# A change to a kernel

A Trainium2 kernel in raw Bass. Each change is traced through the code before it is run; then its result is given, and at the end why.

## The inputs

From the reference program:

~~~python
D_MODEL = 2048
BATCH = 1
SEQ = 256
DEPTH = 2
N_MIXERS = 2
N_RET_LAYERS = (DEPTH + 1) // 2
N_POOL_LAYERS = DEPTH // 2
EPS = 1e-6
N_RET_HEADS = 8
RET_QK_DIM = D_MODEL
RET_V_DIM = 2 * D_MODEL
RET_HEAD_QK = RET_QK_DIM // N_RET_HEADS
RET_HEAD_V = RET_V_DIM // N_RET_HEADS
RET_GATE_DIM = RET_V_DIM
RET_IN_COLS = 2 * RET_QK_DIM + RET_V_DIM + RET_GATE_DIM
RET_CHUNK = 128
ROPE_BASE = 10000.0
POOL_WIDTH = 2 * D_MODEL
POOL_WINDOWS = (2, 4, 8, 16)
POOL_GROUPS = len(POOL_WINDOWS)
POOL_GROUP_DIM = POOL_WIDTH // POOL_GROUPS
DEPTH_2 = 1
CHUNK = 64
PLE_DIM = 256
DN_HEADS = 16
DN_HEAD_DIM = 128
DN_WIDTH = DN_HEADS * DN_HEAD_DIM
SHORT_CONV = 4
CONV_CH = D_MODEL
CONV_KERNEL = 31
N_BRANCHES = 2
IN_SIZES = (3 * DN_WIDTH,
            DN_WIDTH,
            DN_HEADS,
            DN_HEADS,
            2 * CONV_CH,
            CONV_CH,
            N_BRANCHES * D_MODEL)
IN_COLS = sum(IN_SIZES)
_drawn_inputs = setup_inputs
def setup_inputs(seed=0):
    out = dict(first_inputs(seed))
    for name, value in second_inputs(seed + 1).items():
        if name != "x":
            out[name + "_2"] = value
    return out
def setup_inputs(seed=0):
    import zlib
    import numpy as np
    out = dict(_drawn_inputs(seed))
    spreads = {}
    factors = {'pool_b_grp': 8.0, 'b_gate_2': 8.0, 'b_dw_2': 3.751, 'ln_g_2': 2.978, 'ln_b_2': 8.0}
    for name, (base, spread) in spreads.items():
        noise = np.random.default_rng([zlib.crc32(name.encode()), seed]).standard_normal(out[name].shape)
        drawn = base * np.exp(spread * noise) if base else spread * noise
        out[name] = __import__('jax').numpy.asarray(drawn.astype(out[name].dtype))
    for name, factor in factors.items():
        out[name] = (out[name] * factor).astype(out[name].dtype)
    return out
~~~

## The kernel

This version passes the check below. Parts that the changes do not touch are left out, as marked.

~~~python
from contextlib import ExitStack
import concourse.bass as bass
import numpy as np
from concourse import mybir
F32 = mybir.dt.float32
F32R = mybir.dt.float32r
ALU = mybir.AluOpType
ACT = mybir.ActivationFunctionType
AX = mybir.AxisListType
P = 128
SEQ = 256
NT = SEQ // P
DM = 2048
EPS = 1e-6
NB = 512
QT = NB // P
KPC = 2
# ... lines 18 to 20 left out
RET_HEADS = 8
RET_QK = DM // RET_HEADS
HALF = RET_QK // 2
RET_V = 2 * DM
POOL_WINDOWS = (2, 4, 8, 16)
GROUPS = len(POOL_WINDOWS)
GDIM = 2 * DM // GROUPS
DN_HEADS = 16
HG = 4
TAPS = 4
LONG = 31
BLK = 32
# ... lines 33 to 37 left out
R_PER, R_N = 3 * K16, RET_HEADS
RO_PER, RO_N = 2 * K32, 2
P_PER, P_N = 4 * K16 + 2 * (GDIM // (KPC * P)), GROUPS
# ... lines 41 to 58 left out
C_RN = 0
C_GN = C_RN + 16
C_PN = C_GN + 32
C_PS = C_PN + 16
C_PRE = C_PS + 32
# ... lines 64 to 68 left out
C_END = C_WIN + GROUPS * NT
T_N1, T_R, T_N2, T_P, T_N3, T_D, T_Y, T_X3 = 0, 4, 12, 16, 24, 28, 32, 36
M_N1, M_N2, M_FN, M_N3, M_POST, M_PLE = range(6)
def build(nc, dram):
    with ExitStack() as outer:
        sem_of = {}
        def sem(name):
            if name not in sem_of:
                sem_of[name] = outer.enter_context(nc.semaphore(name))
# ... lines 78 to 83 stand in the diff
        H = sb(outer, "H", [P, NT, DM])
        aH = sb(outer, "aH", [P, 16, SEQ], F32R)
        aL = sb(outer, "aL", [P, 16, SEQ], F32R)
        cols = sb(outer, "cols", [P, C_END])
        con = sb(outer, "con", [P, 4, P])
        ident, ones, upper, maskneg = (con[:, n, :] for n in range(4))
# ... lines 90 to 97 left out
        PS = outer.enter_context(nc.psum_tensor("PS", [P, 8, NB], F32))
# ... lines 99 to 101 left out
        with ExitStack() as s:
            oH = sb(s, "oH", [P, 32, SEQ], F32R)
            oL = sb(s, "oL", [P, 32, SEQ], F32R)
            with ExitStack() as r:
# ... lines 106 to 109 left out
                roped = sb(r, "roped", [P, NT, 2, 2, HALF])
                rt = sb(r, "rt", [P, 2, NT, 2, HALF])
                sT = rt[:].rearrange("p a t h n -> p (a t h n)")[:, 0:3 * P]
                qkT = sb(r, "qkT", [P, 2, 2, SEQ])
# ... lines 114 to 117 left out
                oR = sb(r, "oR", [P, NT, NB])
                bst = sb(r, "bst", [P, NT, 6])
                mv = sb(r, "mv", [P, NT, 2])
                rvar = sb(r, "rvar", [P, NT])
                rrs = sb(r, "rrs", [P, NT])
            with ExitStack() as r:
# ... lines 124 to 129 stand in the diff
                mH = sb(r, "mH", [P, 8, SEQ], F32R)
                mL = sb(r, "mL", [P, 8, SEQ], F32R)
                pM = sb(r, "pM", [P, 3 * P])
                pMH = sb(r, "pMH", [P, 3 * P], F32R)
# ... lines 134 to 139 stand in the diff
            with ExitStack() as r:
                yD = sb(r, "yD", [P, HG, SEQ])
                oD = sb(r, "oD", [P, NT, NB])
# ... lines 143 to 213 left out
        diag_in = nc.dram_tensor("diag_in", [P // BLK, NT * HG, BLK, BLK], F32).ap()
        diag_out = nc.dram_tensor("diag_out", [P // BLK, NT * HG, BLK, BLK], F32).ap()
        block = outer.enter_context(nc.Block())
        con_in, cols_in, rot_in, mask_in, first_in, first_hi, first_lo = (
            sem(n) for n in "con_in cols_in rot_in mask_in first_in first_hi first_lo".split())
        x_in = [sem(f"x_in{n}") for n in range(5)]
        raw_in = [sem(f"raw_in{n}") for n in range(RING)]
        hi_done = sem("hi_done")
        lo_done = sem("lo_done")
        multiplied = sem("multiplied")
        t_ps, t_hi, t_lo = sem("t_ps"), sem("t_hi"), sem("t_lo")
        row_sq = [sem(f"row_sq{n}") for n in range(6)]
        row_sum, row_ms, row_rstd, rows_sb = sem("row_sum"), sem("row_ms"), sem("row_rstd"), sem("rows_sb")
        rot_scaled, fn_t, both_done = sem("rot_scaled"), sem("fn_t"), sem("both_done")
# ... lines 228 to 235 stand in the diff
            sem(n) for n in "pu_sb pu_lo pz_sb mix_ps mix_hi mix_lo pm_in pb_in mz_add mz_sb pb_used".split())
        row_in = sem("row_in")
        ba_in, small_hi, small_lo, ba_ps, beta_sb, ad_sb, ea_sb, sp_a, gl_sb, cum_sb = (
            sem(n) for n in ("ba_in small_hi small_lo ba_ps beta_sb ad_sb ea_sb sp_a gl_sb "
                             "cum_sb").split())
        dn_in, conv0_sb, conv_tap, kqv_sb, dt_sub, dt_sb, sq_sb, sqn_sb, en_sb, gk_sb = (
            sem(n) for n in "dn_in conv0_sb conv_tap kqv_sb dt_sub dt_sb sq_sb sqn_sb en_sb gk_sb".split())
        scratch_out, dt_in, xn_in, u_in = (sem(n) for n in "scratch_out dt_in xn_in u_in".split())
        inv_t, inv_done, esq_sb = (sem(n) for n in "inv_t inv_done esq_sb".split())
        k_ps, a_ps, a_sb, t0_sb, tri_ps, m1_sb, tu_sb, iu_sb, fin_sb = (
            sem(n) for n in ("k_ps a_ps a_sb t0_sb tri_ps m1_sb tu_sb iu_sb "
                             "fin_sb").split())
        q_ps, qk_ps, qk_sb, v_ps, vb_sb, ke_sb, rec_ps, rec_sb, vb1_sb, o1_sb = (
            sem(n) for n in "q_ps qk_ps qk_sb v_ps vb_sb ke_sb rec_ps rec_sb vb1_sb o1_sb".split())
        o1s_sb, osq_sb, omean_sb, ors_sb, zd_sb, od_sb = (
            sem(n) for n in "o1s_sb osq_sb omean_sb ors_sb zd_sb od_sb".split())
        g_in, bg_in, sgb_sb, g_read, wl_set, zb_sb, gate_add, ga_sb, fn_t2 = (
            sem(n) for n in "g_in bg_in sgb_sb g_read wl_set zb_sb gate_add ga_sb fn_t2".split())
        long_tap = [sem(f"long_tap{c}") for c in range(QT)]
        mean_ps, mean_sb, uc_sb, usq_sb, usq_ps, std_sb, un_sb, us_sb, ub_sb, ub_hi, ub_lo = (
            sem(n) for n in ("mean_ps mean_sb uc_sb usq_sb usq_ps std_sb un_sb us_sb ub_sb ub_hi "
                             "ub_lo").split())
        gb_sb, yt_sb, ym_sb, mo_sb, tail_in, mp_sb, eb_sb, sp_sb, es_sb, ep_sb, out_sb = (
            sem(n) for n in ("gb_sb yt_sb ym_sb mo_sb tail_in mp_sb eb_sb sp_sb es_sb "
                             "ep_sb out_sb").split())
        def half(bank, c):
            return PS[:, bank + c // 2, (c % 2) * SEQ:(c % 2 + 1) * SEQ]
# ... lines 263 to 273 left out
        def _(sp):
# ... lines 275 to 278 left out
            def piece(u):
                sp.dma_start(xT[:, 2 * u:2 * u + 2], dram["xT"][:, 2 * u:2 * u + 2]).then_inc(x_in[min(u, 4)], 16)
            def masks(lo, hi):
                sp.dma_start(dmask[:, lo:hi], dram["dmask"][:, lo:hi]).then_inc(mask_in, 16)
            piece(0)
            sp.dma_start(cols[:], dram["cols"]).then_inc(cols_in, 16)
# ... lines 285 to 289 left out
            for j in range(RING, 6 * RING):
# ... lines 291 to 293 left out
                if 8 <= j < 12:
                    u = j - 8
                    sp.dma_start(H[:, :, u * NB:(u + 1) * NB], x[:, :, u * NB:(u + 1) * NB]).then_inc(x_in[4], 16)
# ... lines 297 to 310 left out
            def delta_dma(i, first):
                q = i * (D_PER // RING) + (D_AT // RING + 2)
                for j in range(D_PER):
# ... lines 314 to 335 left out
                    if j == LV - 5:
                        sp.wait_ge(inv_done, i + 1)
                        for r in range(P // BLK):
                            rows = diag_out.rearrange("b m (o r) c -> r (b m) o c", r=P // BLK)[r]
                            sp.dma_start(rows, xi[r * BLK:(r + 1) * BLK]).then_inc(scratch_out, 16)
# ... lines 341 to 359 left out
        def _(pool):
# ... lines 361 to 363 left out
            def row_scale(use, t=slice(0, NT)):
                pool.wait_ge(row_sum, use + 1)
                nc.gpsimd.tensor_scalar(ms[:, use, t], ssq[:, use, t], 1.0 / DM, EPS, ALU.mult, ALU.add).then_inc(row_ms, 1)
                pool.wait_ge(row_ms, use + 1)
                nc.gpsimd.tensor_tensor(rstd[:, use, t], ms[:, use, t], mhalf[:, t], ALU.pow).then_inc(row_rstd, 1)
# ... lines 369 to 385 left out
            pool.wait_ge(t_ps, (T_P + 8) * 2)
# ... lines 387 to 406 left out
            def inverse(i):
                x = xn.rearrange("p (r c) -> p r c", c=BLK)
                pool.wait_ge(xn_in, i * 80 + 80)
                for n in range(BLK - 1):
                    rows, width = n // 4 + 1, BLK - 1 - n
                    at = i * (2 * BLK - 2) + 2 * n
                    if n:
                        pool.wait_ge(inv_t, at)
# ... lines 415 to 418 left out
                    pool.wait_ge(inv_t, at + 1)
                    ins = nc.gpsimd.tensor_tensor(xi[:, 0:rows, n + 1:], xi[:, 0:rows, n + 1:], term, ALU.add)
                    ins.then_inc(inv_t, 1)
                pool.wait_ge(inv_t, (i + 1) * (2 * BLK - 2))
# ... lines 423 to 426 left out
            pool.wait_ge(t_lo, (T_P + 8) * QT)
# ... lines 428 to 449 left out
            pool.wait_ge(t_ps, (T_Y + Y_N) * 2)
# ... lines 451 to 456 left out
        def _(act):
            def split_hi(q, j):
                s = j % RING
# ... lines 460 to 473 stand in the diff
                    if b:
                        act.wait_ge(row_sq[use], NT * (b - 1) + t + 1)
                    nc.scalar.activation(to[:, t], src[:, t], ACT.Square,
                                         accum_out=part[:, use, t, b:b + 1]).then_inc(row_sq[use], 1)
            def quarter(v, b):
                return v[:, :, b * NB:(b + 1) * NB]
            def by_token(to, bank, func, use, sem_to):
                for t in range(NT):
                    ins = nc.scalar.activation(to[:, t], PS[:, bank + t], func, scale=rstd[:, use, t:t + 1])
# ... lines 483 to 485 left out
            def norm1(u):
                act.wait_ge(x_in[min(u, 4)], 16 if u < 4 else 64)
                for k in (2 * u, 2 * u + 1):
                    nc.scalar.activation(aH[:, k], xT[:, k], ACT.Copy, scale=cols[:, C_RN + k:C_RN + k + 1]).then_inc(t_hi, 1)
            norm1(0)
            act.wait_ge(first_in, 16)
            nc.scalar.copy(whi[:, 0, 0], raw[:, 0, 0]).then_inc(first_hi, 1)
            act.wait_ge(raw_in[0], 16)
            nc.scalar.copy(whi[:, 0, 1], raw[:, 0, 1]).then_inc(hi_done, 1)
            for j in range(1, RING):
# ... lines 496 to 502 stand in the diff
                    split_hi(q, j + RING)
                    if first and 4 <= j < 8:
                        norm1(j)
                    if first and j == 10:
                        act.wait_ge(x_in[4], 128)
# ... lines 508 to 524 stand in the diff
                by_token(zR, 4, ACT.Silu, M_N1, z_sb)
            head(0, True)
            for i in range(1, R_N):
                head(i, False)
            for b in range(4):
# ... lines 530 to 550 stand in the diff
                        act.wait_ge(row_rstd, M_N2 + 1)
                        by_token(pUH[:, :, b * NB:(b + 1) * NB], 2 * b, ACT.Copy, M_N2, pu_sb)
                    if j == 16:
                        act.wait_ge(pm_in, i * 16 + 16)
                        nc.scalar.copy(pMH[:], pM[:]).then_inc(pu_sb, 1)
                    if j == 19:
                        for b in range(4):
                            act.wait_ge(mix_ps, i * 4 + (b + 1))
                            nc.scalar.copy(mH[:, 2 * b:2 * b + 2].rearrange("p a n -> p (a n)"),
                                           PS[:, 4 + b]).then_inc(mix_hi, 1)
                    if j in (23, 31):
# ... lines 562 to 571 stand in the diff
            for b in range(4):
# ... lines 573 to 580 stand in the diff
                squares(M_FN, b, quarter(H, b), junk[:, 0])
                act.wait_ge(fn_t2, b + 1)
                squares(M_N3, b, quarter(H if b < 3 else XS, b), junk[:, 1])
            split_hi(q, K32 - 1 + RING)
            def norm3(u):
                t_split_hi(T_N3 + u, aH, 4 * u, lambda c: C_PRE + 4 * u + c, 6 - 2 * (u % 2))
            norm3(0)
            norm3(1)
            def decays():
# ... lines 590 to 594 left out
                nc.scalar.activation(sp1[:], sp1[:], ACT.Exp, scale=-1.0).then_inc(sp_a, 1)
# ... lines 596 to 601 left out
            def delta_late(i, n):
                if n == LV:
                    act.wait_ge(tri_ps, i * TRI + M1)
                    act.wait_ge(sqn_sb, i * 2 + 2)
                    for b in (0, 2):
                        rows, cols = slice((b + 1) * BLK, (b + 2) * BLK), slice(b * BLK, (b + 1) * BLK)
# ... lines 608 to 610 left out
                if n == LV + 2:
# ... lines 612 to 617 left out
                    nc.scalar.copy(iU[:].rearrange("p t h n -> p (t h n)"), PS[:, 6:8].rearrange("p b n -> p (b n)")).then_inc(iu_sb, 1)
                if n == LV + 4:
                    act.wait_ge(rec_ps, i * REC + VN0)
                    nc.scalar.copy(vn[:, 0].rearrange("p h n -> p (h n)"), PS[:, 7]).then_inc(rec_sb, 1)
                if n == LV + 5:
                    act.wait_ge(rec_ps, i * REC + ST)
                    nc.scalar.copy(st.rearrange("p h n -> p (h n)"), PS[:, 4]).then_inc(rec_sb, 1)
                if n == LV + 6:
                    act.wait_ge(rec_ps, i * REC + R1)
                    for h in range(HG):
                        nc.scalar.activation(o[:, 1, h], heads(6)[:, 0, h], ACT.Copy,
                                             scale=scalar_of(ecum, i, 1, h)).then_inc(o1_sb, 1)
                    nc.scalar.copy(oD[:, 0], PS[:, 7]).then_inc(o1_sb, 1)
                if n == LV + 7:
                    act.wait_ge(rec_ps, i * REC + VN1)
                    nc.scalar.copy(vn[:, 1].rearrange("p h n -> p (h n)"), PS[:, 4]).then_inc(rec_sb, 1)
# ... lines 634 to 638 left out
            def conv_first(i, y):
                for c in range(HG):
                    w = wcv[:, bass.ds(i * (HG * TAPS) + ((1, 0, 2)[y] * 16 * TAPS + c * TAPS + TAPS - 1), 1)]
                    nc.scalar.activation(yD[:, c], half(2 * (y % 2), c), ACT.Copy, scale=w).then_inc(conv0_sb, 1)
            def delta(i, first):
                q = i * (D_PER // RING) + D_AT // RING
                for j in range(D_PER):
# ... lines 646 to 658 left out
                    if first and j == 6:
                        act.wait_ge(ba_ps, 1)
                        nc.scalar.copy(bT[:], PS[:, 4, 0:SEQ]).then_inc(cum_sb, 1)
# ... lines 662 to 671 left out
                    if first and j == 10:
                        act.wait_ge(ba_ps, 3)
                        nc.scalar.copy(cum[:].rearrange("p t h -> p (t h)"), PS[:, 4, 0:NT * DN_HEADS]).then_inc(cum_sb, 1)
                        nc.scalar.copy(cumT[:], PS[0:2 * DN_HEADS, 4, P:2 * P]).then_inc(cum_sb, 1)
# ... lines 676 to 716 left out
            def gate_b(b):
                act.wait_ge(gate_add, b + (G_N + 1))
                to = (sg, sg1)[b % 2]
                nc.scalar.activation(to[:], to[:], ACT.Sigmoid).then_inc(gb_sb, 1)
            def branch_tail(b):
                t_split_hi(b + T_Y, oaH, b * QT, None, 2 * b)
            for j in range(8 * K16):
# ... lines 724 to 734 left out
                if LN_AT + 6 <= j < LN_AT + 14 and j % 2 == 0:
                    u = (j - LN_AT) // 2 - 3
                    act.wait_ge(un_sb, u + 1)
                    for c in range(QT):
                        k = 4 * u + c
                        nc.scalar.activation(uT[:, k], uT[:, k], ACT.Silu, scale=cols[:, C_LNG + k:C_LNG + k + 1],
                                             bias=cols[:, C_LNB + k:C_LNB + k + 1]).then_inc(us_sb, 1)
                if LN_AT + 6 <= j < LN_AT + 14 and j % 2:
                    u = (j - LN_AT) // 2 - 3
                    act.wait_ge(ub_sb, u + 1)
                    nc.scalar.copy(ubH[:, 4 * u:4 * u + 4].rearrange("p c n -> p (c n)"), ln_tmp[u % 2]).then_inc(ub_hi, 1)
# ... lines 746 to 751 left out
            for b in range(4):
# ... lines 753 to 758 left out
                nc.scalar.copy(quarter(mo, b), PS[:, 2 * (b % 2):2 * (b % 2) + 2]).then_inc(mo_sb, 1)
                squares(M_POST, b, PS[:, 2 * (b % 2):2 * (b % 2) + 2], junk2[:, 0])
                if b == 1:
                    act.wait_ge(tail_in, 48)
                    nc.scalar.copy(pTh[:], pT[:]).then_inc(small_hi, 1)
            def norm_x3(u):
                t_split_hi(T_X3 + u, aH, 4 * u, None, 6 - 2 * (u % 2))
            for j in range(E_PER):
# ... lines 767 to 770 left out
                nc.scalar.copy(eb[:, :, j * NB:(j + 1) * NB], PS[:, 2 * (j % 2):2 * (j % 2) + 2]).then_inc(eb_sb, 1)
            for b in range(4):
# ... lines 773 to 778 left out
                if b < 3:
# ... lines 780 to 784 left out
                    squares(M_PLE, b, quarter(eb, b), junk2[:, 1])
# ... lines 786 to 791 left out
            nc.scalar.activation(ms[:, M_PLE, 1:2], ssq[:, M_PLE, 1:2], ACT.Sqrt, scale=1.0 / DM,
                                 bias=epsilon[:, 0:1]).then_inc(row_ms, 1)
        @block.vector
        def _(dve):
            def split_lo(q, j):
# ... lines 797 to 811 stand in the diff
                nc.vector.tensor_reduce(ssq[:, use], part[:, use], AX.X, ALU.add).then_inc(row_sum, 1)
            def quarter(v, b):
                return v[:, :, b * NB:(b + 1) * NB]
            dve.sem_inc(lo_done, RING)
            dve.sem_inc(g_read, 3)
            dve.sem_inc(h_out, 2)
            def norm1(u):
                for k in (2 * u, 2 * u + 1):
                    dve.wait_ge(t_hi, k + 1)
                    nc.vector.scalar_tensor_tensor(out=aL[:, k], in0=xT[:, k], scalar=cols[:, C_RN + k:C_RN + k + 1],
                                                   in1=aH[:, k].bitcast(F32), op0=ALU.mult,
                                                   op1=ALU.subtract).then_inc(t_lo, 1)
# ... lines 824 to 826 left out
            nc.vector.tensor_tensor(wlo[:, 0, 0], raw[:, 0, 0], whi[:, 0, 0].bitcast(F32), ALU.subtract).then_inc(first_lo, 1)
            dve.wait_ge(hi_done, 1)
            nc.vector.tensor_tensor(wlo[:, 0, 1], raw[:, 0, 1], whi[:, 0, 1].bitcast(F32), ALU.subtract).then_inc(lo_done, 1)
# ... lines 830 to 837 stand in the diff
                steps = ((0, cos, 1, sin, ALU.subtract), (0, sin, 1, cos, ALU.add))
                for n, (ha, fa, hb, fb, op) in enumerate(steps):
                    if n:
                        dve.wait_ge(rope_done, i * 2 + 1)
                    nc.vector.tensor_tensor(rt[:, 0], x[:, :, :, ha], fa, ALU.mult).then_inc(rope_t, 1)
                    nc.vector.tensor_tensor(rt[:, 1], x[:, :, :, hb], fb, ALU.mult).then_inc(rope_t, 1)
                    dve.wait_ge(rope_t, i * 4 + 2 * (n + 1))
                    nc.vector.tensor_tensor(roped[:, :, :, n], rt[:, 0], rt[:, 1], op).then_inc(rope_done, 1)
            def group_stats(i):
                dve.wait_ge(o_ps, i + 1)
# ... lines 848 to 853 left out
            def group_norm(i):
                dve.wait_ge(rrs_done, i * 2 + 2)
                dve.wait_ge(bst_done, i * (2 * NT) + 2 * NT)
                for t in range(NT):
                    nc.vector.tensor_scalar(oR[:, t], PS[:, 6 + t], mv[:, t, 0:1], rrs[:, t:t + 1],
                                            ALU.subtract, ALU.mult).then_inc(on_sb, 1)
            def head(i, first):
                q = i * (R_PER // RING) + R_AT // RING
                for j in range(R_PER):
# ... lines 863 to 867 left out
                    if first and j == 13:
                        dve.wait_ge(row_rstd, M_N1 + 1)
                        dve.wait_ge(rot_in, 16)
# ... lines 871 to 883 stand in the diff
                        nc.vector.tensor_tensor(sT, PS[:, 6, 0:3 * P],
                                                dmask[:, bass.ds(i, 1)].rearrange("p a n -> p (a n)"),
                                                ALU.mult).then_inc(sT_sb, 1)
                        dve.wait_ge(v_sb, i * 2 + 1)
                        for t in range(NT):
                            ins = nc.vector.scalar_tensor_tensor(out=vL[:, t], in0=PS[:, 2 + t],
                                                                 scalar=rstd[:, M_N1, t:t + 1],
# ... lines 891 to 897 stand in the diff
                        group_stats(i)
                    if not first and j == 20:
                        group_norm(i)
# ... lines 901 to 904 left out
                nc.vector.tensor_tensor(oR[:], oR[:], zR[:], ALU.mult).then_inc(oz_sb, 1)
            head(0, True)
            for i in range(1, R_N):
                head(i, False)
            for b in range(4):
# ... lines 910 to 919 stand in the diff
                nc.vector.tensor_tensor(quarter(H, b), PS[:, 2 * (b % 2):2 * (b % 2) + 2], quarter(H, b),
# ... lines 921 to 938 stand in the diff
                            ins = nc.vector.scalar_tensor_tensor(out=pUL[:, t, b * NB:(b + 1) * NB], in0=PS[:, 2 * b + t],
                                                                 scalar=rstd[:, M_N2, t:t + 1], in1=cut, op0=ALU.mult,
                                                                 op1=ALU.subtract)
                        ins.then_inc(pu_lo, 1)
                    if j == 19:
                        for b in range(4):
                            dve.wait_ge(mix_hi, i * 4 + (b + 1))
# ... lines 946 to 951 stand in the diff
                        if w == 0:
                            dve.wait_ge(pb_in, i * 16 + 16)
                        dve.wait_ge(t_ps, i * 4 + (T_P + w) * 2)
                        for t in range(NT):
                            ins = nc.vector.scalar_tensor_tensor(out=mz[:, t], in0=PS[:, 2 * w + t],
                                                                 scalar=cols[:, bass.ds(i * NT + (C_WIN + t), 1)],
                                                                 in1=pB[:, w * NB:(w + 1) * NB], op0=ALU.mult,
                                                                 op1=ALU.add)
                        ins.then_inc(mz_add, 1)
# ... lines 961 to 968 stand in the diff
                group(i, False)
            for b in range(4):
# ... lines 971 to 978 stand in the diff
                nc.vector.tensor_tensor(quarter(H, b), PS[:, 2 * (b % 2):2 * (b % 2) + 2], quarter(H, b),
                                        ALU.add).then_inc(h_out, 1)
# ... lines 981 to 983 left out
                else:
                    dve.wait_ge(h_out, 2 + 4 + 4)
                nc.vector.tensor_tensor(quarter(H if b < 3 else XS, b), quarter(H, b),
# ... lines 987 to 991 left out
            nc.vector.tensor_copy(quarter(H, 3), quarter(XS, 3)).then_inc(fn_t2, 1)
# ... lines 993 to 1072 left out
            def conv(i, y, k):
                at = (1, 0, 2)[y] * 16 * TAPS
                for c in range(HG):
                    src = half(2 * (y % 2), c)
# ... lines 1077 to 1183 left out
            def tap(i, k):
                for c in range(QT):
# ... lines 1186 to 1192 left out
                    to = yl[:, c] if k < LONG - 1 else uT[:, bass.ds(i * QT + c, 1)].rearrange("p a n -> p (a n)")
# ... lines 1194 to 1297 left out
            for b in range(4):
# ... lines 1299 to 1308 left out
                if b == 1:
                    dve.wait_ge(small_hi, 2)
                    nc.vector.tensor_tensor(pTl[:], pT[:], pTh[:].bitcast(F32), ALU.subtract).then_inc(small_lo, 1)
# ... lines 1312 to 1327 left out
            for b in range(4):
# ... lines 1329 to 1334 left out
                if b < 3:
                    dve.wait_ge(sp_sb, b + 1)
                    dve.wait_ge(eb_sb, 4)
                    nc.vector.tensor_tensor(quarter(eb, b), quarter(eb, b), sgp[:], ALU.mult).then_inc(es_sb, 1)
# ... lines 1339 to 1342 left out
            def gated_squares(t):
                piece = quarter(eb, 3)[:, t]
                dve.wait_ge(sp_sb, 4 + t)
                nc.vector.tensor_tensor(piece, piece, sgp[:, t], ALU.mult).then_inc(es_sb, 1)
# ... lines 1347 to 1351 left out
            def weighted(t):
                piece = quarter(eb, 3)[:, t]
                nc.vector.tensor_tensor(piece, piece, rple[:, 3 * NB:], ALU.mult).then_inc(ep_sb, 1)
            def result(t, u):
                piece = quarter(eb, u)[:, t]
# ... lines 1357 to 1376 left out
        def _(pe):
# ... lines 1378 to 1402 left out
            def chunk_b(q, j, kt, bank, last):
                s = j % RING
                pe.wait_ge(lo_done, q * RING + (RING + j + 1))
                for k in range(KPC):
                    for c in range(QT):
# ... lines 1408 to 1412 left out
                        ins = mm(half(bank, c), wlo[:, s, k, w], aH[:, kt + k], start=False, stop=end,
                                 skip_group_check=True)
                ins.then_inc(multiplied, 1)
            def transpose_tiles(src, bank=6):
                for c in range(QT):
                    for t in range(NT):
                        ins = nc.tensor.transpose(half(bank, c)[:, t * P:(t + 1) * P], src[:, t, c * P:(c + 1) * P], ident)
                    if c % 2:
                        ins.then_inc(t_ps, 1)
            def quarter(v, b):
                return v[:, :, b * NB:(b + 1) * NB]
            def spread(use, u, src, ready, value):
                pe.wait_ge(ready, value)
                if use + u > 1:
                    pe.wait_ge(t_lo, (use + u - (1 if u else 0)) * QT)
                transpose_tiles(quarter(src, u), 6 - 2 * (u % 2))
            pe.sem_inc(multiplied, RING)
            pe.wait_ge(warm, 1)
# ... lines 1431 to 1439 stand in the diff
                    b, k = (j // 4 % 3, j // 12 * 4 + j % 4) if first else (j // K16, j % K16)
                    if first and b == 0:
                        pe.wait_ge(t_lo, KPC * (k + 1))
# ... lines 1443 to 1462 stand in the diff
                               skip_group_check=True)
                            ins = mm(PS[:, 6, SEQ:3 * P], qkT[:, 1, h, P:SEQ], qkT[:, 0, h, P:SEQ], start=False,
                                     stop=h == 1, skip_group_check=True)
                        ins.then_inc(sT_ps, 1)
                    if j == (23 if first else 19):
                        pe.wait_ge(sT_sb, i * 3 + 3)
                        for bank, at, t, first_t in ((6, 0, 0, True), (7, P, 0, True), (7, SEQ, 1, False)):
                            key = slice(at, at + P)
                            mm(PS[:, bank], sTH[:, key], vH[:, t], start=first_t, stop=False)
                            mm(PS[:, bank], sTH[:, key], vL[:, t], start=False, stop=False)
                            ins = mm(PS[:, bank], sTL[:, key], vH[:, t], start=False, stop=bank == 6 or t == 1)
                        ins.then_inc(o_ps, 1)
            head(0, True)
            for i in range(1, R_N):
                head(i, False)
            for b in range(4):
                q = (RO_AT + b * K32) // RING
                pe.wait_ge(h_out, b + 1)
                for j in range(K32):
# ... lines 1482 to 1493 stand in the diff
                    b = j // K16
                    if j == 16 or j == 24:
                        pe.wait_ge(pu_lo, i * 2 + (b - 1))
# ... lines 1497 to 1509 stand in the diff
                        for c in range(8):
                            out, ch = half(4, c), slice(c * P, (c + 1) * P)
# ... lines 1512 to 1518 left out
                pe.wait_ge(mix_lo, i * 4 + 4)
                for w in range(2):
# ... lines 1521 to 1532 stand in the diff
            for b in range(4):
                q = (PO_AT + b * K32) // RING
                pe.wait_ge(h_out, 4 + b + 1)
                for j in range(K32):
# ... lines 1537 to 1544 stand in the diff
            norm3(1)
            def by_head(bank, lhsT, rhs, tiles=range(NT), rows=slice(0, P), at=0, width=P):
                for n, t in enumerate(tiles):
                    for h in range(HG):
                        ins = mm(PS[rows, bank + n, h * P + at:h * P + at + width], lhsT(t, h), rhs(t, h), start=h == 0,
                                 stop=True, skip_group_check=True)
                return ins
            def turn(bank, src):
                for t in range(NT):
                    for h in range(HG):
                        ins = nc.tensor.transpose(PS[:, bank + t, h * P:(h + 1) * P], src(t, h), ident)
                return ins
            def below(lhsT, rhs):
                for b in (0, 2):
                    rows, cols = slice(b * BLK, (b + 1) * BLK), slice((b + 1) * BLK, (b + 2) * BLK)
                    for t in range(NT):
                        for h in range(HG):
                            ins = mm(PS[cols, 4 + t, h * P + b * BLK:h * P + (b + 1) * BLK], lhsT(rows, cols, t, h),
                                     rhs(rows, cols, t, h), start=h == 0, stop=True, skip_group_check=True)
                return ins
            def delta_late(i, n):
# ... lines 1566 to 1575 left out
                if n == LV + 2:
# ... lines 1577 to 1580 left out
                    turn(6, lambda t, h: iT[:, t, h]).then_inc(tri_ps, 1)
# ... lines 1582 to 1606 left out
            def delta(i, first):
                q = i * (D_PER // RING) + D_AT // RING
                for j in range(D_PER):
# ... lines 1610 to 1616 left out
                    if first and j in (0, 2, 4, 6):
                        if j in (2, 4):
                            norm3(j // 2 + 1)
                        pe.wait_ge(t_lo, (T_N3 + j // 2 + 1) * QT)
# ... lines 1621 to 1655 left out
                    if j == 12:
# ... lines 1657 to 1662 left out
                        turn(6, lambda t, h: kqv[:, 0, h, t * P:(t + 1) * P]).then_inc(k_ps, 1)
# ... lines 1664 to 1888 left out
~~~

## The check

Each version is built for the chip and then run in the instruction-level simulator with its race detector on. The run must end, and the outputs must be finite and agree with the reference within bounds. A version can fail by a data race, a semaphore race, a deadlock, NaN or inf, wrong values, a read of memory that it has not written, or a refusal by the build. The simulator fills memory that was never written with NaN and refuses most reads of bytes that still belong to an earlier tile.

## Change 1, to the kernel above

~~~diff
--- before.py
+++ after.py
@@ -78,6 +78,8 @@
             return sem_of[name]
         def sb(stack, name, shape, dt=F32):
             return stack.enter_context(nc.sbuf_tensor(name, shape, dt))
+        def by_channel(v):
+            return v.rearrange("p (c n) -> p c n", c=QT)
         raw = sb(outer, "raw", [P, RING, KPC, NB])
         whi = sb(outer, "whi", [P, RING, KPC, NB], F32R)
         wlo = sb(outer, "wlo", [P, RING, KPC, NB], F32R)
@@ -124,6 +126,7 @@
                 with ExitStack() as b:
                     mz = sb(b, "mz", [P, NT, NB])
                     pB = sb(b, "pB", [P, GDIM])
+                    mz_turned = sb(b, "mz_turned", [P, 2, QT, SEQ])
                 pUH = sb(r, "pUH", [P, NT, GDIM], F32R)
                 pUL = sb(r, "pUL", [P, NT, GDIM], F32R)
                 pZ = sb(r, "pZ", [P, NT, GDIM])
@@ -134,6 +137,10 @@
             with ExitStack() as r:
                 row = sb(r, "row", [P, DM])
                 junk = sb(r, "junk", [P, 2, NT, NB])
+            o_turned = by_channel(roped[:].rearrange("p t a h n -> p (t a h n)"))
+            h_turned = by_channel(junk[:, 1].rearrange("p t n -> p (t n)"))
+            flat_roped = roped[:].rearrange("p t a h n -> p t (a h n)")
+            flat_qkT = qkT[:].rearrange("p a h n -> p (a h) n")
         with ExitStack() as s:
             oaH = sb(s, "oaH", [P, 16, SEQ], F32R)
             oaL = sb(s, "oaL", [P, 16, SEQ], F32R)
@@ -228,8 +235,8 @@
         const_set, warm = sem("const_set"), sem("warm")
         h_out = sem("h_out")
         stored = sem("stored")
-        rope_t, rope_done, qkT_ps, qkT_sb, sT_ps, sT_sb, v_sb, o_ps = (
-            sem(n) for n in "rope_t rope_done qkT_ps qkT_sb sT_ps sT_sb v_sb o_ps".split())
+        rope_t, rope_done, qkT_sb, sT_ps, sT_sb, v_sb, o_ps = (
+            sem(n) for n in "rope_t rope_done qkT_sb sT_ps sT_sb v_sb o_ps".split())
         bst_done, rrs_done, on_sb, z_sb, oz_sb = (
             sem(n) for n in "bst_done rrs_done on_sb z_sb oz_sb".split())
         pu_sb, pu_lo, pz_sb, mix_ps, mix_hi, mix_lo, pm_in, pb_in, mz_add, mz_sb, pb_used = (
@@ -460,14 +467,15 @@
                 act.wait_ge(raw_in[s], q * 16 + 16 * (j // RING + 1))
                 act.wait_ge(multiplied, q * RING + (j + 1))
                 nc.scalar.copy(whi[:, s], raw[:, s]).then_inc(hi_done, 1)
-            def t_split_hi(use, dst, kt, scale, bank=6):
+            def t_split_hi(use, dst, kt, scale, bank=6, turned=None):
                 for c in range(QT):
                     act.wait_ge(t_ps, use * 2 + (c // 2 + 1))
+                    piece = half(bank, c) if turned is None else turned[:, c]
                     to = dst[:, bass.ds(kt + c, 1), :].rearrange("p a n -> p (a n)")
                     if scale is None:
-                        nc.scalar.copy(to, half(bank, c)).then_inc(t_hi, 1)
+                        nc.scalar.copy(to, piece).then_inc(t_hi, 1)
                     else:
-                        nc.scalar.activation(to, half(bank, c), ACT.Copy,
+                        nc.scalar.activation(to, piece, ACT.Copy,
                                              scale=cols[:, bass.ds(scale(c), 1)]).then_inc(t_hi, 1)
             def squares(use, b, src, to):
                 for t in range(NT):
@@ -496,7 +504,7 @@
                 norm1(j)
                 split_hi(0, j)
             def head_tail(i):
-                t_split_hi(i + T_R, oH, i * QT, lambda c: i * QT + (C_GN + c))
+                t_split_hi(i + T_R, oH, i * QT, lambda c: i * QT + (C_GN + c), turned=o_turned)
             def head(i, first):
                 q = i * (R_PER // RING) + R_AT // RING
                 for j in range(R_PER):
@@ -508,17 +516,13 @@
                     if first and 10 <= j < 12:
                         for b in (2 * j - 20, 2 * j - 19):
                             squares(M_N1, b, quarter(H, b), XS[:, :, b * NB:(b + 1) * NB])
-                    if not first and j == (3 if i == 1 else 1):
+                    if not first and j == 5:
                         head_tail(i - 1)
-                    if j == (18 if first else 11):
-                        act.wait_ge(qkT_ps, i + 1)
-                        nc.scalar.copy(qkT[:].rearrange("p a h n -> p (a h n)"),
-                                       PS[:, 6:8].rearrange("p b n -> p (b n)")).then_inc(qkT_sb, 1)
                     if j == (19 if first else 15):
                         done(act, q, j)
                         act.wait_ge(row_rstd, M_N1 + 1)
                         by_token(vH, 2, ACT.Copy, M_N1, v_sb)
-                    if j == (21 if first else 16):
+                    if j == (22 if first else 16):
                         act.wait_ge(sT_sb, i * 3 + 1)
                         nc.scalar.copy(sTH[:], sT).then_inc(v_sb, 1)
                 done(act, q, R_PER - 1)
@@ -530,21 +534,20 @@
                 q = (RO_AT + b * K32) // RING
                 for j in range(K32):
                     split_hi(q, j + RING)
-                    if b == 0 and j == 1:
+                    if b == 0 and j == 5:
                         head_tail(R_N - 1)
-                    if b and j == 2:
-                        t_split_hi(T_N2 + b - 1, aH, 4 * (b - 1), lambda c: C_PN + 4 * (b - 1) + c)
+                    if b and j == 7:
+                        t_split_hi(T_N2 + b - 1, aH, 4 * (b - 1), lambda c: C_PN + 4 * (b - 1) + c, turned=h_turned)
                 act.wait_ge(h_out, 2 + b + 1)
                 squares(M_N2, b, quarter(H, b), junk[:, 0])
             def group(i, first):
                 q = i * (P_PER // RING) + P_AT // RING
                 for j in range(P_PER):
                     split_hi(q, j + RING)
-                    if j == 1:
-                        if first:
-                            t_split_hi(T_N2 + 3, aH, 12, lambda c: C_PN + 12 + c)
-                        else:
-                            group_tail(i - 1, 1)
+                    if first and j == 1:
+                        t_split_hi(T_N2 + 3, aH, 12, lambda c: C_PN + 12 + c)
+                    if not first and j in (0, 5):
+                        group_tail(i - 1, j // 5)
                     if j in (7, 15):
                         done(act, q, j)
                         b = j // 8
@@ -562,10 +565,9 @@
                         done(act, q, j)
                         b = j // 8 - 2
                         by_token(pZ[:, :, b * NB:(b + 1) * NB], 2 * b, ACT.Silu, M_N2, pz_sb)
-                    if j == 38:
-                        group_tail(i, 0)
             def group_tail(i, w):
-                t_split_hi(i * 2 + (T_P + w), oH, i * 8 + 4 * w, lambda c: i * 8 + (C_PS + 4 * w + c))
+                t_split_hi(i * 2 + (T_P + w), oH, i * 8 + 4 * w, lambda c: i * 8 + (C_PS + 4 * w + c),
+                           turned=mz_turned[:, w])
             group(0, True)
             for i in range(1, P_N):
                 group(i, False)
@@ -573,8 +575,8 @@
                 q = (PO_AT + b * K32) // RING
                 for j in range(K32 - 1):
                     split_hi(q, j + RING)
-                    if b == 0 and j == 1:
-                        group_tail(P_N - 1, 1)
+                    if b == 0 and j in (0, 5):
+                        group_tail(P_N - 1, j // 5)
                 if b < 3:
                     split_hi(q, K32 - 1 + RING)
                 act.wait_ge(h_out, 2 + 4 + b + 1)
@@ -797,15 +799,23 @@
                 s = j % RING
                 dve.wait_ge(hi_done, q * RING + (j + 1))
                 nc.vector.tensor_tensor(wlo[:, s], raw[:, s], whi[:, s].bitcast(F32), ALU.subtract).then_inc(lo_done, 1)
-            def t_split_lo(use, hi, lo, kt, scale, bank=6):
+            def turn(src, to, steps):
+                for n in steps:
+                    i, q = divmod(n, 4)
+                    taken = src[i * BLK:(i + 1) * BLK].rearrange("p t (c q r) -> p t c q r", q=4, r=BLK)[:, :, :, q]
+                    put = to[q * BLK:(q + 1) * BLK].rearrange("p c (t i m) -> p t c i m", t=NT, i=4)[:, :, :, i]
+                    ins = nc.vector.transpose(put, taken)
+                return ins
+            def t_split_lo(use, hi, lo, kt, scale, bank=6, turned=None):
                 for c in range(QT):
                     dve.wait_ge(t_hi, use * QT + (c // 2 * 2 + 2))
+                    piece = half(bank, c) if turned is None else turned[:, c]
                     h = hi[:, bass.ds(kt + c, 1), :].rearrange("p a n -> p (a n)").bitcast(F32)
                     to = lo[:, bass.ds(kt + c, 1), :].rearrange("p a n -> p (a n)")
                     if scale is None:
-                        nc.vector.tensor_tensor(to, half(bank, c), h, ALU.subtract).then_inc(t_lo, 1)
+                        nc.vector.tensor_tensor(to, piece, h, ALU.subtract).then_inc(t_lo, 1)
                     else:
-                        nc.vector.scalar_tensor_tensor(out=to, in0=half(bank, c), scalar=cols[:, bass.ds(scale(c), 1)],
+                        nc.vector.scalar_tensor_tensor(out=to, in0=piece, scalar=cols[:, bass.ds(scale(c), 1)],
                                                        in1=h, op0=ALU.mult, op1=ALU.subtract).then_inc(t_lo, 1)
             def row_total(use):
                 dve.wait_ge(row_sq[use], 8)
@@ -830,8 +840,15 @@
             for j in range(1, RING):
                 norm1(j)
                 split_lo(0, j)
-            def head_tail(i):
-                t_split_lo(i + T_R, oH, oL, i * QT, lambda c: i * QT + (C_GN + c))
+            def turn_head(i, j):
+                if j == 0:
+                    dve.wait_ge(oz_sb, i + 1)
+                if j < 4:
+                    ins = turn(oR, o_turned, range(4 * j, 4 * j + 4))
+                    if j == 3:
+                        ins.then_inc(t_ps, 2)
+                if j == 5:
+                    t_split_lo(i + T_R, oH, oL, i * QT, lambda c: i * QT + (C_GN + c), turned=o_turned)
             def rope(i):
                 x = PS[:, 0:2].rearrange("p t (a h n) -> p t a h n", a=2, h=2)
                 cos, sin = (rot[:, n][:, :, None, :].to_broadcast([P, NT, 2, HALF]) for n in range(2))
@@ -871,13 +888,23 @@
                         for t in range(NT):
                             ins = nc.vector.tensor_scalar(rot[:, :, t], rot[:, :, t], rstd[:, M_N1, t:t + 1], None, ALU.mult)
                         ins.then_inc(rot_scaled, 1)
-                    if not first and j == (3 if i == 1 else 1):
-                        head_tail(i - 1)
+                    if not first:
+                        turn_head(i - 1, j)
                     if j == (15 if first else 7):
                         dve.wait_ge(rot_scaled, 1)
                         done(dve, q, j)
                         rope(i)
-                    if j == (20 if first else 15):
+                    turning = range(16, 20) if first else range(8, 12)
+                    if j in turning:
+                        if j == turning[0]:
+                            dve.wait_ge(rope_done, i * 2 + 2)
+                            if i:
+                                dve.wait_ge(sT_ps, i)
+                        n = turning.index(j)
+                        ins = turn(flat_roped, flat_qkT, range(4 * n, 4 * n + 4))
+                        if n == 3:
+                            ins.then_inc(qkT_sb, 1)
+                    if j == (21 if first else 15):
                         if first:
                             dve.wait_ge(mask_in, 64)
                         dve.wait_ge(sT_ps, i + 1)
@@ -891,7 +918,7 @@
                                                                  in1=vH[:, t].bitcast(F32), op0=ALU.mult,
                                                                  op1=ALU.subtract)
                         ins.then_inc(sT_sb, 1)
-                    if j == (21 if first else 16):
+                    if j == (22 if first else 16):
                         dve.wait_ge(v_sb, i * 2 + 2)
                         nc.vector.tensor_tensor(sTL[:], sT, sTH[:].bitcast(F32), ALU.subtract).then_inc(sT_sb, 1)
                     if j == (23 if first else 19):
@@ -910,10 +937,16 @@
                 q = (RO_AT + b * K32) // RING
                 for j in range(K32):
                     split_lo(q, j + RING)
-                    if b == 0 and j == 1:
-                        head_tail(R_N - 1)
-                    if b and j == 2:
-                        t_split_lo(T_N2 + b - 1, aH, aL, 4 * (b - 1), lambda c: C_PN + 4 * (b - 1) + c)
+                    if b == 0:
+                        turn_head(R_N - 1, j)
+                    if b and 2 <= j < 6:
+                        if j == 2:
+                            dve.wait_ge(h_out, 2 + b)
+                        ins = turn(quarter(H, b - 1), h_turned, range(4 * j - 8, 4 * j - 4))
+                        if j == 5:
+                            ins.then_inc(t_ps, 2)
+                    if b and j == 7:
+                        t_split_lo(T_N2 + b - 1, aH, aL, 4 * (b - 1), lambda c: C_PN + 4 * (b - 1) + c, turned=h_turned)
                 done(dve, q, K32 - 1)
                 if b == 0:
                     dve.wait_ge(x_in[4], 128)
@@ -921,18 +954,32 @@
                                         ALU.add).then_inc(h_out, 1)
             row_total(M_N2)
             def group_tail(i, w):
-                t_split_lo(i * 2 + (T_P + w), oH, oL, i * 8 + 4 * w, lambda c: i * 8 + (C_PS + 4 * w + c))
+                t_split_lo(i * 2 + (T_P + w), oH, oL, i * 8 + 4 * w, lambda c: i * 8 + (C_PS + 4 * w + c),
+                           turned=mz_turned[:, w])
+            def turn_group(i, w, n):
+                if n == 0:
+                    dve.wait_ge(mz_sb, i * 2 + (w + 1))
+                ins = turn(mz, mz_turned[:, w], range(4 * n, 4 * n + 4))
+                if n == 3:
+                    ins.then_inc(t_ps, 2)
+            def after_group(i, j):
+                if j == 0:
+                    group_tail(i, 0)
+                if j < 4:
+                    turn_group(i, 1, j)
+                if j == 5:
+                    group_tail(i, 1)
             def group(i, first):
                 q = i * (P_PER // RING) + P_AT // RING
                 for j in range(P_PER):
                     split_lo(q, j + RING)
-                    if j == 1:
-                        if first:
-                            t_split_lo(T_N2 + 3, aH, aL, 12, lambda c: C_PN + 12 + c)
-                        else:
-                            group_tail(i - 1, 1)
+                    if first and j == 1:
+                        t_split_lo(T_N2 + 3, aH, aL, 12, lambda c: C_PN + 12 + c)
+                    if not first:
+                        after_group(i - 1, j)
                     if j in (7, 15):
                         b = j // 8
+                        dve.wait_ge(t_lo, (T_P + 2 * i) * QT)
                         dve.wait_ge(pu_sb, i * 3 + (b + 1))
                         for t in range(NT):
                             cut = pUH[:, t, b * NB:(b + 1) * NB].bitcast(F32)
@@ -946,6 +993,8 @@
                             nc.vector.tensor_tensor(mL[:, 2 * b:2 * b + 2].rearrange("p a n -> p (a n)"), PS[:, 4 + b],
                                                     mH[:, 2 * b:2 * b + 2].rearrange("p a n -> p (a n)").bitcast(F32),
                                                     ALU.subtract).then_inc(mix_lo, 1)
+                    if j > 35:
+                        turn_group(i, 0, j - 36)
                     if j in (35, 39):
                         w = (j - 35) // 4
                         done(dve, q, j)
@@ -961,8 +1010,6 @@
                         dve.wait_ge(pz_sb, i * 2 + (w + 1))
                         dve.wait_ge(mz_add, i * 2 + (w + 1))
                         nc.vector.tensor_tensor(mz[:], mz[:], pZ[:, :, w * NB:(w + 1) * NB], ALU.mult).then_inc(mz_sb, 1)
-                    if j == 38:
-                        group_tail(i, 0)
                 dve.sem_inc(pb_used, 1)
             group(0, True)
             for i in range(1, P_N):
@@ -971,8 +1018,8 @@
                 q = (PO_AT + b * K32) // RING
                 for j in range(K32 - 1):
                     split_lo(q, j + RING)
-                    if b == 0 and j == 1:
-                        group_tail(P_N - 1, 1)
+                    if b == 0:
+                        after_group(P_N - 1, j)
                 if b < 3:
                     split_lo(q, K32 - 1 + RING)
                 done(dve, q, K32 - 1)
@@ -1431,9 +1478,6 @@
             for n in range(WARM):
                 mm(PS[:, 7, 0:P], XS[:, 0, 0:P], XS[:, 0, 0:P], start=True, stop=True)
             pe.sem_inc(t_ps, 8)
-            def head_tail(i):
-                pe.wait_ge(oz_sb, i + 1)
-                transpose_tiles(oR)
             def head(i, first):
                 q = i * (R_PER // RING) + R_AT // RING
                 for j in range(R_PER):
@@ -1443,20 +1487,7 @@
                     chunk_a(q, j, k * KPC, aH, aL, 2 * b, k == K16 - 1, first and j == 0)
                     if first and j == 11:
                         pe.wait_ge(con_in, 16)
-                    if not first and j == (3 if i == 1 else 1):
-                        head_tail(i - 1)
-                    if j == (18 if first else 11):
-                        pe.wait_ge(rope_done, i * 2 + 2)
-                        if first:
-                            pe.wait_ge(t_lo, T_R * QT)
-                        else:
-                            pe.wait_ge(t_lo, i * QT + T_R * QT)
-                        for e in range(4):
-                            for t in range(NT):
-                                at = (e % 2) * SEQ + t * P
-                                ins = nc.tensor.transpose(PS[:, 6 + e // 2, at:at + P], roped[:, t, e // 2, e % 2], ident)
-                        ins.then_inc(qkT_ps, 1)
-                    if j == (20 if first else 15):
+                    if j == (21 if first else 15):
                         pe.wait_ge(qkT_sb, i + 1)
                         for h in range(2):
                             mm(PS[:, 6, 0:SEQ], qkT[:, 1, h, 0:P], qkT[:, 0, h, :], start=h == 0, stop=h == 1,
@@ -1482,12 +1513,6 @@
                     if b == 0 and j == K32 - 2:
                         pe.wait_ge(t_lo, (T_R + R_N) * QT)
                     chunk_a(q, j, j * KPC, oH, oL, 2 * (b % 2), j == K32 - 1)
-                    if b == 0 and j == 1:
-                        head_tail(R_N - 1)
-                    if b and j == 2:
-                        pe.wait_ge(h_out, 2 + b)
-                        pe.wait_ge(t_lo, (T_N2 + b - 1) * QT)
-                        transpose_tiles(quarter(H, b - 1))
             def group(i, first):
                 q = i * (P_PER // RING) + P_AT // RING
                 for j in range(4 * K16):
@@ -1497,13 +1522,10 @@
                     if first and j == 6:
                         pe.wait_ge(t_lo, (T_N2 + 4) * QT)
                     chunk_a(q, j, (j % K16) * KPC, aH, aL, 2 * (b % 2), j % K16 == K16 - 1)
-                    if j == 1:
-                        if first:
-                            pe.wait_ge(h_out, 2 + 4)
-                            pe.wait_ge(t_lo, (T_N2 + 3) * QT)
-                            transpose_tiles(quarter(H, 3))
-                        else:
-                            group_tail(i - 1, 1)
+                    if first and j == 1:
+                        pe.wait_ge(h_out, 2 + 4)
+                        pe.wait_ge(t_lo, (T_N2 + 3) * QT)
+                        transpose_tiles(quarter(H, 3))
                     if j == 19:
                         pe.wait_ge(pu_lo, i * 2 + 2)
                         pe.wait_ge(pu_sb, i * 3 + 3)
@@ -1521,12 +1543,6 @@
                     pe.wait_ge(pz_sb, i * 2 + (w + 1))
                     for k in range(4):
                         chunk_a(q, 4 * K16 + 4 * w + k, k * KPC, mH, mL, 2 * w, k == 3)
-                        if w == 1 and k == 2:
-                            group_tail(i, 0)
-            def group_tail(i, w):
-                pe.wait_ge(mz_sb, i * 2 + (w + 1))
-                pe.wait_ge(t_lo, i * (2 * QT) + (T_P + w) * QT)
-                transpose_tiles(mz)
             group(0, True)
             for i in range(1, P_N):
                 group(i, False)
@@ -1537,8 +1553,6 @@
                     if b == 0 and j == K32 - 2:
                         pe.wait_ge(t_lo, (T_P + 8) * QT)
                     chunk_a(q, j, j * KPC, oH, oL, 2 * (b % 2), j == K32 - 1)
-                    if b == 0 and j == 1:
-                        group_tail(P_N - 1, 1)
             def norm3(u):
                 spread(T_N3, u, XS, rows_sb, NT * (u + 1))
             norm3(0)
~~~

### Trace

1. The hunks in order.
 - `by_channel` gives a `[P, QT, n]` view.
 - `mz_turned` [P,2,4,256] joins the inner stack `b`, whose bytes are reused by `pUH` and `pUL`.
 - `o_turned` views `roped`, `h_turned` views `junk[:, 1]`, and `flat_roped` and `flat_qkT` are views too.
 - `qkT_ps` goes.
 - ACT: `t_split_hi` takes `turned`; head tails move to j 5, `h_turned` tails to j 7, group tails to j 0 and 5; the `qkT` copy goes; `sTH` moves to j 22 in the first head.
 - DVE: the new `turn` does 32x32 transposes; `turn_head`, `turn_group` and `after_group` call it; a `t_lo` wait is added at j 7 and 15; head 0's steps shift by one.
 - PE: most transposes go, with their `oz_sb`, `rope_done`, `h_out`, `mz_sb` and `t_lo` waits; one transpose for `T_N2 + 3` stays.

2. Space and aliasing. `mz` is 2*512*4 = 4096 bytes and `pB` is 4096, together the 8192 of `pUH`. `mz_turned` is 2*4*256*4 = 8192, exactly `pUL`. The stack grows by nothing beyond `pUL`'s end.

3. Can `pUL` overwrite `mz_turned` while ACT still reads it? The write at j 7 follows `dve.wait_ge(t_lo, (T_P + 2 * i) * QT)`. For i = 1 that is 72, both tails of group 0. Each `t_lo` step waited on its pair's `t_hi`, so ACT's reads are over. In the other direction, `turn_group(i, 0, 0)` at j 36 writes `pUL` bytes after DVE waited at j 19 for `mix_hi` up to i*4+4; ACT counts that after `mix_ps`, so PE has finished the mix. Closed. ACT's `pUH` write at j 7 overlays `mz`, but its tail at j 5 waited on `t_ps`, counted by the last transpose that reads `mz`.

4. Does `mz` survive until its turn ends? Transposes for w = 0 run at j 36 to 39. At j 39 the turn comes before the w = 1 write, on the same queue, and that write waits `t_ps` at i*4+34, which the turn's increment supplies. For w = 1, steps j 0 to 3 of the next group run before anything rewrites those bytes. The last group uses `after_group(P_N - 1, j)` in the output phase.

5. Is `t_ps`, now counted by PE and DVE, ambiguous? PE adds 8 at the start; heads add 2 each from DVE, giving 24; three `h_turned` uses give 30. PE's remaining transpose waits `t_lo` (T_N2+3)*QT = 60, so it comes after those and makes 32. The first `mz` turn follows DVE's own split of that piece. Later `spread(T_N3, ...)` waits `t_lo` 96. The two engines' increments are ordered by these waits.

6. `roped` against `o_turned`. In head i, `turn_head(i - 1, j)` writes at j 0 to 3, both engines split at j 5, and `rope(i)` overwrites at j 7 after DVE has waited on all four `t_hi`. The previous `flat_roped` reads were earlier on DVE. `qkT` is rewritten only after `dve.wait_ge(sT_ps, i)`. No unordered access remains here.

7. PE's removed waits. Bank 6 at j 15 must not be written while `group_norm(i - 1)` reads it. PE waits `qkT_sb` at i+1, posted by DVE after that norm in its queue. In the output phase, chunks through j 13 read `oH` up to kt 27, head 6, split before head 7's `qkT_sb`; j 14 waits `t_lo` 48. These orders hold.

8. Deadlock in head 0? `rope_done` comes at j 15, transposes at j 16 to 19, PE's wait at 21, DVE's `sT` at 21, ACT's `sTH` at 22 and DVE's `sTL` at 22. Each waits on an earlier step, so there is no cycle.

9. `h_turned` is `junk[:, 1]`. ACT's squares in this phase use `junk[:, 0]`, so they do not meet. For b = 2, DVE overwrites after its split of b = 1, which waited on `t_hi`.

10. Does `turn` map blocks correctly? The source is `rearrange("p t (c q r) -> p t c q r", ...)[:, :, :, q]`, of shape [32, 2, 4, 32], ordered t then c. The destination is a `rearrange` of `p c (t i m)`, with `[:, :, :, i]`. The Trainium skill's page on VectorE: DVE Perf Modes says this transpose acts on 32x32 blocks independently, giving separately transposed blocks. Nothing in that description exchanges the two outer free dimensions.

11. Run by hand for i = 0, q = 0, pairing blocks in pattern order.
 - Block 0: source (t0, c0) to destination (c0, t0), right.
 - Block 1: source (t0, c1) to destination (c0, t1), wrong.
 - Block 2: source (t0, c2) to destination (c1, t0), wrong.
 - Block 4: source (t1, c0) to destination (c2, t0), wrong.
 - Block 7: (t1, c3) to (c3, t1), right.
 Six of eight blocks land in the wrong channel group or token tile.

12. Is the permutation undone by a reader? `qkT[:, 1, h, 0:P]` takes e = 2+h, tokens 0 to 127, the true (c, t) layout; `turned[:, c]` pairs with `cols` at `C_GN + c`. So `sT`, `oH` and `aH` would all use misplaced blocks. The Trainium skill does not describe a transpose that reverses all the dimensions.

13. Weighing. Synchronisation and aliasing close on printed lines. The outer dimensions in `turn` disagree on every use, on every schedule. All bytes are written and finite, so the forecast is finite wrong values. A build refusal is the nearest alternative.

Verdict before the run: it gives wrong values (chance of passing: 36 in 100).

### Result

The version passed the check. It also gave the right result on a Trainium2 chip.

## Why change 1 passed

A near version failed with a data race:

~~~text
RaceCondition: Single-core race (core 0)
WRITE(pUL) without proper synchronization with prior op READ(mz_turned) which is DVE instruction #879, but this WRITE is only synchronized with DVE instructions through #876.
[cut]
~~~

From that version to this one:

~~~diff
--- before.py
+++ after.py
@@ -980,4 +980,5 @@
                     if j in (7, 15):
                         b = j // 8
+                        dve.wait_ge(t_lo, (T_P + 2 * i) * QT)
                         dve.wait_ge(pu_sb, i * 3 + (b + 1))
                         for t in range(NT):
~~~

The place where the near version broke is `pUL`. Stack `b` closes before `pUH` and `pUL` are taken, so `mz_turned`'s 8192 bytes lie under `pUL`. In group i, DVE's `group_tail(i - 1, 1)` reads `mz_turned` at `j == 5`, and DVE itself writes `pUL` at `j` 7. The `t_hi` waits cover ACT's reads, not DVE's own.

The near version lacked `dve.wait_ge(t_lo, (T_P + 2 * i) * QT)`. Its message names the write of `pUL` and a read of `mz_turned` by DVE instruction #879, with synchronisation only through #876. #879 is likely in that tail. The deciding rule, from the message: DVE's program order does not by itself clear a read for a later write on the same engine. The VectorE page agrees in spirit for a read after a write; this is a write after a read.

The added wait needs 64 for i = 0 and 72 for i = 1. Group 0's two tails add eight to 64, so 72 means all their reads have finished.

The values hold because `turn` pairs blocks between two views of shape [32, 2, 4, 32] that are both ordered t then c, which fits the correct result on simulator and chip.

The trace in hindsight. Step 11 went wrong. Step 10 says "Nothing in that description exchanges the two outer free dimensions", and nothing needed to: step 11 took the destination as ordered c then t, but its printed `rearrange` ends in `p t c i m`. Step 11's six misplaced blocks follow from that misreading only. The views are printed: source (t, c, r), destination (t, c, m), the same outer order. Each element then lands at its channel's partition and its token's column, which `turned[:, c]` and `qkT[:, 1, h, 0:P]` need. Step 12's conclusion that `sT`, `oH` and `aH` would use misplaced blocks, and step 13's that the outer dimensions "disagree on every use", are therefore false too.

Step 3 quoted the right line but asked only about ACT. The message names a read by DVE itself.

Step 6 likewise gave `t_hi` as the closure for `rope(i)` overwriting `o_turned`. That covers ACT; DVE's own reads are likely covered by the wait on `rope_t`, posted by later DVE instructions, before `roped` is written. Its separate removal was not run. Step 6's "earlier on DVE" and step 9's order after the split also rest on program order alone; the waits on `oz_sb` and `h_out`, which later DVE instructions post, likely close those two.

To carry over. When a new buffer is laid under another tile, check the overwriting engine's own earlier reads for a completion wait too, not only other engines' reads. For a block transpose with extra dimensions, read the order of both printed views and test it against the layout the readers use before calling it wrong.
